# A change to a kernel

A Trainium2 kernel in raw Bass. Each change is traced through the code before it is run; then its result is given, and at the end why.

## The inputs

From the reference program:

~~~python
D_MODEL = 1024
BATCH = 1
SEQ = 512
DEPTH = 1
HEAD_DIM = 64
SB_WIDTH = D_MODEL // 2
N_HEADS_SB = SB_WIDTH // HEAD_DIM
DSA_WIDTH = D_MODEL // 2
N_HEADS_DSA = DSA_WIDTH // HEAD_DIM
KV_DIM = HEAD_DIM
IDX_HEADS = 8
IDX_DIM = 64
INDEX_TOPK_MAX = 256
BLOCK_Q = 128
REL_BUCKETS = 32
REL_MAX_DIST = 128
N_EXPERTS = 16
N_GROUPS = 4
EXPERTS_PER_GROUP = N_EXPERTS // N_GROUPS
TOP_K = 2
D_EXPERT = D_MODEL // 2
N_MOD = 6
EPS = 1e-6
IN_SIZES = [SB_WIDTH, SB_WIDTH, SB_WIDTH,
            DSA_WIDTH, KV_DIM, KV_DIM,
            IDX_HEADS * IDX_DIM, IDX_DIM, IDX_HEADS,
            D_MODEL, D_MODEL]
N_IN = int(sum(IN_SIZES))
IN_OFFSETS = [int(o) for o in np.cumsum(IN_SIZES)[:-1]]
kernel_name = "hybrid_stickbreak_dsa_grouped_moe_adaln"
_drawn_inputs = setup_inputs
def setup_inputs(seed: int = 0) -> dict:
    key = jax.random.key(seed)
    ks = jax.random.split(key, 20)
    f32 = jnp.float32
    nrm = lambda k, shape, s: jax.random.normal(k, shape, f32) * s
    return {
        "x": nrm(ks[0], (BATCH, SEQ, D_MODEL), 1.0),
        "c": nrm(ks[1], (BATCH, D_MODEL), 1.0),
        "w_ada": nrm(ks[2], (DEPTH, D_MODEL, N_MOD * D_MODEL), 0.5 * D_MODEL ** -0.5),
        "b_ada": nrm(ks[3], (DEPTH, N_MOD * D_MODEL), 0.02),
        "norm1_g": 1.0 + nrm(ks[4], (DEPTH, D_MODEL), 0.02),
        "w_in": nrm(ks[5], (DEPTH, D_MODEL, N_IN), D_MODEL ** -0.5),
        "q_norm_g": 1.0 + nrm(ks[6], (DEPTH, HEAD_DIM), 0.02),
        "k_norm_g": 1.0 + nrm(ks[7], (DEPTH, KV_DIM), 0.02),
        "rel_bias": nrm(ks[8], (REL_BUCKETS, N_HEADS_DSA), 0.5),
        "w_o_a": nrm(ks[9], (DEPTH, SB_WIDTH, D_MODEL), SB_WIDTH ** -0.5),
        "w_o_b": nrm(ks[10], (DEPTH, DSA_WIDTH, D_MODEL), DSA_WIDTH ** -0.5),
        "w_out": nrm(ks[11], (DEPTH, D_MODEL, D_MODEL), D_MODEL ** -0.5),
        "norm2_g": 1.0 + nrm(ks[12], (DEPTH, D_MODEL), 0.02),
        "router_w": nrm(ks[13], (D_MODEL, N_EXPERTS), D_MODEL ** -0.5),
        "router_b": nrm(ks[14], (N_EXPERTS,), 0.01),
        "w_gate": nrm(ks[15], (DEPTH, N_EXPERTS, D_MODEL, D_EXPERT), D_MODEL ** -0.5),
        "w_up": nrm(ks[16], (DEPTH, N_EXPERTS, D_MODEL, D_EXPERT), D_MODEL ** -0.5),
        "w_down": nrm(ks[17], (DEPTH, N_EXPERTS, D_EXPERT, D_MODEL), D_EXPERT ** -0.5),
    }
def setup_inputs(seed=0):
    import zlib
    import numpy as np
    out = dict(_drawn_inputs(seed))
    spreads = {}
    factors = {'norm1_g': 5.329,
     'q_norm_g': 8.0,
     'k_norm_g': 8.0,
     'rel_bias': 3.441,
     'norm2_g': 3.106,
     'router_b': 3.045}
    for name, (base, spread) in spreads.items():
        noise = np.random.default_rng([zlib.crc32(name.encode()), seed]).standard_normal(out[name].shape)
        drawn = base * np.exp(spread * noise) if base else spread * noise
        out[name] = __import__('jax').numpy.asarray(drawn.astype(out[name].dtype))
    for name, factor in factors.items():
        out[name] = (out[name] * factor).astype(out[name].dtype)
    return out
~~~

## The kernel

This version passes the check below. Parts that the changes do not touch are left out, as marked.

~~~python
from contextlib import ExitStack
import numpy as np
import concourse.bass as bass
from concourse import mybir
F32 = mybir.dt.float32
F32R = mybir.dt.float32r
BF16 = mybir.dt.bfloat16
I32 = mybir.dt.int32
ALU = mybir.AluOpType
ACT = mybir.ActivationFunctionType
AX = mybir.AxisListType
P = 128
D = 1024
S = 512
KD = D // P
NT = S // P
DH = 64
HEADS = 8
HW = HEADS * DH
# ... lines 20 to 24 left out
EPS = 1e-6
BUCKETS = 32
BUCKET_DIST = 128
BIAS_LEN = 640
# ... lines 29 to 34 left out
C_QA, C_KA, C_VA, C_QB = 0, HW, 2 * HW, 3 * HW
C_KVB = 4 * HW
C_QI = C_KVB + 2 * DH
C_KI = C_QI + HW
C_WI = C_KI + DH
C_GA = C_WI + HEADS
KVW = 2 * DH + HEADS
C_GB = C_GA + D
RAW = 4
SPL = 3
CH = 2048
EC = 6
E_RAW = 6
E_SPL = 4
# ... lines 49 to 56 left out
def hybrid_layer(nc, x, c, w_ada, b_ada, norm1_g, w_in, q_norm_g, k_norm_g, rel_bias, w_o_a, w_o_b,
                 w_out, norm2_g, router_w, router_b, w_gate, w_up, w_down, onehot, out):
    mod_d = nc.dram_tensor("mod_scratch", [2, 1, 2 * D], F32, kind="Internal").ap()
    bias_d = nc.dram_tensor("bias_scratch", [HEADS, BIAS_LEN], F32, kind="Internal").ap()
    BASE = 16640
# ... lines 62 to 68 stand in the diff
    act_lo = at("act_lo", [KD, S], F32R, 96)
    g_a = at("gate_a", [KD, S], F32, 16)
    g_b = at("gate_b", [KD, S], F32, 64)
    h2_hi = act_hi[:, :, :].rearrange("p k s -> p (k s)").rearrange("p (t d) -> p t d", t=NT)
    h2_lo = act_lo[:, :, :].rearrange("p k s -> p (k s)").rearrange("p (t d) -> p t d", t=NT)
    xres = at("xres", [NT, D], F32, 112)
# ... lines 75 to 84 left out
    va = at("va", [NT, HW], F32, 160)
    kiT = at("kiT", [S], F32, 168)
    kbT = at("kbT", [S], F32, 170)
    vb = at("vb", [NT, P], F32, 172)
    oh_sb = at("oh_sb", [BIAS_LEN], F32, 128)
# ... lines 90 to 100 stand in the diff
    ab = [at(f"ab{i}", [2, S - P * i], F32, 187 + (0, 4, 7, 9)[i]) for i in range(NT)]
    rel = at("relu_tmp", [2, S], F32, 197)
    lrow = [at(f"lrow{i}", [2, S], F32, 182 + 4 * i) for i in range(2)]
# ... lines 104 to 136 left out
    def tiny(name, shape, dt=F32):
        kb = small[0]
        n = int(np.prod(shape)) * (2 if dt == BF16 else 4)
        small[0] = kb + (n + 31) // 32 * 32 / 1024
        return at(name, shape, dt, kb)
    ident = tiny("ident", [P])
    ones = tiny("ones", [P])
    negones = tiny("negones", [P])
    negtri = tiny("negtri", [P])
    before = tiny("before", [P])
    identb = tiny("identb", [P], BF16)
    neg_ge = tiny("neg_ge", [P], BF16)
    neg_gt = tiny("neg_gt", [P], BF16)
# ... lines 150 to 155 stand in the diff
    epsc = tiny("epsc", [1])
    wi = tiny("wi", [NT, HEADS])
    st = tiny("st", [NT, 10])
# ... lines 159 to 167 left out
    with ExitStack() as ctx:
        psum = ctx.enter_context(nc.psum_tensor("ps", [P, 8, 512], F32))
        ps = [psum[:, i, :] for i in range(8)]
        zt = [psum[:, 0:2, :], psum[:, 2:4, :]]
        sd = psum[:, 5:7, :]
        def sem(name):
            return ctx.enter_context(nc.semaphore(name))
        wk = w_in[0].rearrange("(c k p) n -> c p k n", k=4, p=P)
        def cols(buf, n0, n1, nk=4):
            return buf[:, :].rearrange("p (k n) -> p k n", k=nk)[:, :, n0:n1]
        chunks = []
        def add_w(name, pieces, nk=4):
            chunks.append((name, nk, pieces))
        def add_in(name, col):
            for h in range(2):
# ... lines 183 to 203 stand in the diff
        wk8 = w_in[0].rearrange("(k p) n -> p k n", p=P)
        for g in range(8):
            add_w(f"g{g}", [(0, 256, wk8[:, :, C_GA + 256 * g:C_GA + 256 * g + 256])], 8)
# ... lines 207 to 215 left out
        N_RAW = len(chunks)
        first = {}
        for n, ch in enumerate(chunks):
# ... lines 219 to 244 stand in the diff
        pool_chain = sem("pool_chain")
        dve_chain = sem("dve_chain")
        act_chain = sem("act_chain")
        sc_ready = sem("sc_ready")
# ... lines 249 to 255 stand in the diff
        oa_ps, oa_hi, oa_sp = sem("oa_ps"), sem("oa_hi"), sem("oa_sp")
        side_ps, side_sb = sem("side_ps"), sem("side_sb")
        score_ok, score_cut = sem("score_ok"), sem("score_cut")
        mask_ready = sem("mask_ready")
        l_ps, l_sb, p_exp, p_norm, pT_ps, pT_sb = (
            sem(n) for n in ("l_ps", "l_sb", "p_exp", "p_norm", "pT_ps", "pT_sb"))
# ... lines 262 to 265 left out
        h2T_ps, h2T_sb, r_ps, r_exp, r_sel, pos_ps, route_ok = (
            sem(n) for n in ("h2T_ps", "h2T_sb", "router_ps", "router_exp", "route_sel", "pos_ps", "route_ok"))
        r_lg = sem("router_logits")
        sel_ready, hg_ps, hg_hi, hg_sp, g_ps, u_ps, silu_ok, hid_ok, hidT_ps, hidT_h, hidT_sp = (
            sem(n) for n in ("sel_ready", "hg_ps", "hg_hi", "hg_split", "gate_ps", "up_ps", "silu_ok", "hid_ok",
                             "hidT_ps", "hidT_hi", "hidT_split"))
        st_x1, idx_ok, y_sb, scat = sem("st_x1"), sem("slot_index"), sem("y_scaled"), sem("scattered")
# ... lines 273 to 279 stand in the diff
        SEGS += [("wo0", 0, False), ("wo1", 1, False)]
        seg_at = {name: n for n, (name, _, _) in enumerate(SEGS)}
        def seg_done(name, m):
            return 4 * seg_at[name] + m + 1
        def half_before(name):
            half = SEGS[seg_at[name]][1]
            return 4 * sum(1 for _, h, _ in SEGS[:seg_at[name]] if h == half)
        def bank(name, m):
            return ps[4 * SEGS[seg_at[name]][1] + m]
# ... lines 289 to 300 stand in the diff
        HP = HEADS // 2
        STEPS = [(hp, i) for hp in range(HP) for i in range(NT - 1, -1, -1)]
        def sp_tile(hp, i):
# ... lines 304 to 317 left out
        def _(sp):
            sp.dma_start(c_col[:, :], c[0].rearrange("(k p) -> p k", p=P),
                         allow_slow_non_contiguous=True).then_inc(ld_c, 16)
            def load(n):
                if raw_prev[n] is not None:
                    sp.wait_ge(chunk_split, raw_prev[n] + 1)
                name, nk, pieces = chunks[n]
# ... lines 325 to 335 stand in the diff
            dv = w_down[0].rearrange("e (c k p) d -> e c p k d", k=2, p=P)
            def load_e(z, r, src, nk, e, h):
                sp.dma_start(e_raw[r][:, :].rearrange("p (k n) -> p k n", k=nk),
                             src[bass.ds(e, 1), h].rearrange("a p k n -> (a p) k n")).then_inc(e_in[r], 16)
# ... lines 340 to 376 left out
        def _(pool):
            n_chain = [0]
            def link(ins):
                n_chain[0] += 1
                ins.then_inc(pool_chain, 1)
                pool.wait_ge(pool_chain, n_chain[0])
# ... lines 383 to 394 stand in the diff
            link(pool.memset(negones[:, :], -1.0))
            link(pool.memset(negtri[:, :], -1.0))
            tri(negtri, 0.0, ALU.is_ge, 0, 1, -1)
            link(pool.memset(before[:, :], 1.0))
            tri(before, 0.0, ALU.is_gt, 0, -1, 1)
            link(pool.memset(neg_ge[:, :], BIG_NEG))
# ... lines 401 to 407 stand in the diff
                      allow_small_or_imprecise_dtypes=True).then_inc(const_ready, 1)
            pool.dma_start(qkg[:, 0:DH], q_norm_g.partition_broadcast(P).rearrange("p a d -> p (a d)")).then_inc(ld_small, 16)
            pool.dma_start(qkg[:, DH:2 * DH], k_norm_g.partition_broadcast(P).rearrange("p a d -> p (a d)")).then_inc(ld_small, 16)
            pool.dma_start(rw[:, :, :], router_w.rearrange("(k p) e -> p k e", p=P)).then_inc(ld_small, 16)
            pool.dma_start(rb[:, :], router_b.partition_broadcast(P)).then_inc(ld_small, 16)
            pool.wait_ge(bias_sb, 1)
            pool.dma_start(bias_d, bv_sb[0:HEADS, :]).then_inc(st_bias, 16)
            def toep_load(half, signal):
# ... lines 416 to 424 stand in the diff
                    pool.wait_ge(evac[0], half_before("ada1") + 4)
                    pool.dma_start(mod_d[0], modrow[0:1, :]).then_inc(st_mod, 16)
            pool.wait_ge(evac[1], half_before("ada2") + 4)
            pool.dma_start(mod_d[1], modrow[0:1, :]).then_inc(st_mod, 16)
            for i in range(1, NT):
                pool.wait_ge(score_ok, HEADS * i)
                cut = score[(i - 1) % 2][:, P * i:P * i + P]
                pool.affine_select(out=cut, in_=cut, compare_op=ALU.is_ge, fill=FUTURE, base=0,
                                   pattern=[[-1, P]], channel_multiplier=1).then_inc(score_cut, 1)
# ... lines 434 to 470 left out
        def _(pe):
            def split_ready(n):
                pe.wait_ge(chunk_split, n + 1)
            def three(o, a, b, start, stop):
                pe.matmul(o, a[0], b[1], start=start, stop=False)
                pe.matmul(o, a[1], b[0], start=False, stop=False)
                return pe.matmul(o, a[0], b[0], start=False, stop=stop)
            def wpart(w, k, n0, n1):
                s_ = spl_slot[w]
                return (w_hi[s_][:, 512 * k + n0:512 * k + n1], w_lo[s_][:, 512 * k + n0:512 * k + n1])
            def seg(name, X, between=None):
                stationary = SEGS[seg_at[name]][2]
                if half_before(name):
                    pe.wait_ge(evac[SEGS[seg_at[name]][1]], half_before(name))
                raws = first[name]
                for ci, n in enumerate(raws):
                    split_ready(n)
                    if ci and between:
                        between()
                    for m in range(4):
                        for k in range(4):
                            kk = 4 * ci + k
                            go, end = ci == 0 and k == 0, ci == len(raws) - 1 and k == 3
                            xs = slice(0, S) if stationary else slice(P * m, P * m + P)
                            xx = tuple(part[:, kk, xs] for part in X)
                            if stationary:
                                last = three(bank(name, m)[:, :], wpart(w_of[n], k, P * m, P * m + P), xx, go, end)
                            else:
                                last = three(bank(name, m)[:, :], xx, wpart(w_of[n], k, 0, 512), go, end)
                        if ci == len(raws) - 1:
                            last.then_inc(seg_ready, 1)
                        elif m == 3:
                            last.then_inc(w_used, 1)
            def ada_seg(part):
                name = f"ada{part}"
                if half_before(name):
                    pe.wait_ge(evac[SEGS[seg_at[name]][1]], half_before(name))
                pe.wait_ge(chunk_split, first[name][-1] + 1)
# ... lines 509 to 552 stand in the diff
            seg("qi", H, lambda: ada_seg(2))
            def head(t, h, c0, c1):
                o = DH * (h % 2)
# ... lines 556 to 569 left out
            def suffix(m):
                hp, i = STEPS[m]
                pe.wait_ge(sp_ready, m + 1)
                for r in range(2):
# ... lines 574 to 577 left out
                    last = pe.matmul(zt[m % 2][:, r, 0:P], identb[:, :], neg_ge[:, :], start=False, stop=True,
                                     skip_group_check=True)
# ... lines 580 to 592 left out
            def side_task(kind, a, hp):
# ... lines 594 to 597 left out
                if kind == "idx":
                    for r in range(2):
                        last = pe.matmul(sd[:, r, 0:P * (a + 1)], head(qiT, 2 * hp + r, P * a, P * a + P),
                                         kiT[DH * r:DH * r + DH, 0:P * (a + 1)], start=True, stop=True,
                                         skip_group_check=True)
# ... lines 603 to 611 left out
            def gates_to(end):
                while n_fill[0] < min(end, 128):
                    t = n_fill[0]
                    n_fill[0] += 1
                    b, kk = t // 8, t % 8
                    n = first[f"g{b // 2}"][0]
                    s_ = spl_slot[w_of[n]]
# ... lines 619 to 775 left out
            def down(X, z0, z):
# ... lines 777 to 779 left out
                for h in range(2):
                    pe.wait_ge(e_split, z + h + 1)
                    s_ = (z0 + h) % E_SPL
# ... lines 783 to 838 left out
        def _(act):
            n_chain = [0]
            def link(ins):
                n_chain[0] += 1
                ins.then_inc(act_chain, 1)
                act.wait_ge(act_chain, n_chain[0])
            def high(n):
                w = w_of[n]
                act.wait_ge(raw_in[raw_slot[n]], fill[n])
                if spl_prev[w] is not None:
                    act.wait_ge(*used[spl_prev[w]])
                nk = chunks[n][1]
                top = max(b for _, b, _ in chunks[n][2])
                act.activation(cols(w_hi[spl_slot[w]], 0, top, nk), cols(raw[raw_slot[n]], 0, top, nk), ACT.Copy
# ... lines 853 to 881 stand in the diff
                for m in range(4):
                    act.wait_ge(seg_ready, seg_done(name, m))
# ... lines 884 to 892 stand in the diff
                    act.activation(modrow[0:1, 512 * m:512 * m + 512], bank(name, m)[0:1, :], ACT.Copy
                                   ).then_inc(evac[SEGS[seg_at[name]][1]], 1)
            act.wait_ge(seg_ready, seg_done("misc", 0))
            act.activation(kiT[:, :], bank("misc", 0)[:, :], ACT.Copy).then_inc(evac[1], 1)
            for r in range(2):
                act.wait_ge(seg_ready, seg_done("misc", 1 + r))
                kv = bank("misc", 1 + r)[:, 0:2 * KVW].rearrange("p (t n) -> p t n", t=2)
                rows = slice(2 * r, 2 * r + 2)
                for c_ in range(2):
# ... lines 902 to 919 stand in the diff
            high(next(todo))
            seg_copy("ka", kaT)
# ... lines 922 to 927 stand in the diff
            n_side = [0]
            def side_task(kind, a, hp):
                n = n_side[0]
# ... lines 931 to 988 left out
            def exps(p):
# ... lines 990 to 992 left out
                for r in range(2):
                    c_ = 2 * (p % 2) + r
                    act.activation(lrow[p % 2][:, r, 0:w], lrow[p % 2][:, r, 0:w], ACT.Exp, scale=-1.0,
                                   bias=nmax[:, c_:c_ + 1],
                                   accum_out=rsum[:, c_:c_ + 1]).then_inc(p_exp, 1)
# ... lines 998 to 1088 left out
            for tt in range(NT):
                act.wait_ge(r_lg, 1)
                act.activation(comb[:, tt, :], comb[:, tt, :], ACT.Exp, bias=nmax[:, tt:tt + 1],
                               accum_out=rsum[:, tt:tt + 1]).then_inc(r_exp, 1)
# ... lines 1093 to 1145 left out
        def _(dve):
            n_chain = [0]
            def link(ins):
                n_chain[0] += 1
                ins.then_inc(dve_chain, 1)
                dve.wait_ge(dve_chain, n_chain[0])
            def low(n):
# ... lines 1153 to 1155 left out
                s_ = spl_slot[w]
                hi, lo, r = (cols(t, 0, top, chunks[n][1]) for t in (w_hi[s_], w_lo[s_], raw[raw_slot[n]]))
                dve.tensor_tensor(lo, r, hi.bitcast(F32), ALU.subtract).then_inc(chunk_split, 1)
            def ada_step(n):
                part, k = int(chunks[n][0][3]), n_ada[0] % KD
                n_ada[0] += 1
                if k == 0:
                    dve.wait_ge(ld_bada[part], 16)
                dve.wait_ge(raw_in[raw_slot[n]], fill[n])
                a = acc[part % 2][:, :]
                dve.scalar_tensor_tensor(out=a, in0=raw[raw_slot[n]][:, :], scalar=sc_col[:, k:k + 1], in1=a,
# ... lines 1167 to 1213 stand in the diff
            dve.tensor_reduce(st[:, :, :], qk_sq[:, :, :, :], AX.X, ALU.add).then_inc(qk_var, 1)
            dve.wait_ge(qk_sd, 1)
            link(dve.reciprocal(st[:, :, :], st[:, :, :]))
            for tt in range(NT):
                link(dve.tensor_tensor(qkn[:, tt], qkn[:, tt], st[:, tt, :].unsqueeze(2).broadcast_to([P, 10, DH]), ALU.mult))
            dve.wait_ge(ld_small, 64)
            for tt in range(NT):
                dve.tensor_tensor(qkn[:, tt, 0:8], qkn[:, tt, 0:8],
                                  qkg[:, 0:DH].unsqueeze(1).broadcast_to([P, 8, DH]), ALU.mult)
# ... lines 1223 to 1229 stand in the diff
                dve.wait_ge(z_soft, m + 1)
                link(dve.scalar_tensor_tensor(out=t[:, :, :], in0=zt[m % 2][:, :, 0:S - P * i], scalar=0.0, in1=t[:, :, :],
                                              op0=ALU.max, op1=ALU.add))
# ... lines 1233 to 1293 left out
            def rows(p):
# ... lines 1295 to 1563 left out
~~~

## The check

Each version is built for the chip and then run in the instruction-level simulator with its race detector on. The run must end, and the outputs must be finite and agree with the reference within bounds. A version can fail by a data race, a semaphore race, a deadlock, NaN or inf, wrong values, a read of memory that it has not written, or a refusal by the build. The simulator fills memory that was never written with NaN and refuses most reads of bytes that still belong to an earlier tile. The race detector takes semaphore waits and drains, with what follows from them, as order. Queue order serves between TensorE's matmuls and transposes, except in the row-tile case below; on another engine it does not order a compute instruction's write after an earlier compute instruction's read, whatever the distance. It also counts as data races, when nothing orders them, two engines on one PSUM bank and 32-partition quadrant, reads included; two matmuls from different row tiles of one tiling mode into one bank and quadrant; and two Pool instructions in which different Q7 cores both read or both write the same 16 partitions, the cores being counted from each operand's start partition. A wait on an engine's compute instruction covers its earlier compute instructions. Most reads of SBUF or PSUM bytes last written under another tensor's name are refused, padding included.

## Change 1, to the kernel above

~~~diff
--- before.py
+++ after.py
@@ -62,7 +62,7 @@
     def at(name, shape, dt, kb):
         assert BASE + kb * 1024 + int(np.prod(shape[1:])) * (2 if dt == BF16 else 4) <= 229368
         return nc.alloc_sbuf_tensor_at(name, [P] + shape, dt, offset=BASE + int(kb * 1024))
-    raw = [at(f"raw{i}", [CH], F32, 8 * i) for i in range(RAW)]
+    raw = [at(f"raw{i}", [CH], F32, 8 * i) for i in range(RAW)] + [at(f"raw_early{i}", [CH], F32, 152 + 8 * i) for i in range(2)]
     w_hi = [at(f"w_hi{i}", [CH], F32R, 32 + 16 * i) for i in range(SPL)]
     w_lo = [at(f"w_lo{i}", [CH], F32R, 40 + 16 * i) for i in range(SPL)]
     act_hi = at("act_hi", [KD, S], F32R, 80)
@@ -90,11 +90,12 @@
     rel_sb = at("rel_sb", [HEADS], F32, 131)
     bv_sb = at("bv_sb", [BIAS_LEN], F32, 132)
     acc = [at(f"acc{i}", [2 * D], F32, 174 + 8 * i) for i in range(2)]
-    hn = [at(f"hn{i}", [D], F32, 182 + 4 * i) for i in range(2)]
+    xT = at("xT", [KD, S], F32, 136)
+    hfull = at("hfull", [4, S], F32, 190)
+    accm = [at(f"accm{i}", [S], F32, 198 + 2 * i) for i in range(2)]
+    junk1 = [at(f"junk1{i}", [D], F32, 144 + 4 * i) for i in range(2)]
+    bgrow = at("bgrow", [P], F32, 135)
     modrow = at("modrow", [2 * D], F32, 190)
-    shift1 = at("shift1", [D], F32, 190)
-    amp1 = at("amp1", [D], F32, 194)
-    g1row = at("g1row", [D], F32, 198)
     qk_sq = at("qk_sq", [NT, 10, DH], F32, 152)
     sp_late = [[at(f"sp{i}{b}", [2, S - P * i], F32, 174 + b * 3 + (i == 2)) for b in range(2)] for i in (2, 3)]
     sp_soon = [at(f"sp{i}", [2, S - P * i], F32, 180 + 4 * i) for i in range(2)]
@@ -150,6 +151,8 @@
     iota = tiny("iota", [P])
     c_col = tiny("c_col", [KD])
     sc_col = tiny("sc_col", [KD])
+    bg = tiny("bg", [3, KD])
+    mod1 = tiny("mod1", [2, KD])
     qkg = tiny("qkg", [2 * DH])
     rw = tiny("rw", [KD, N_EXP])
     rb = tiny("rb", [N_EXP])
@@ -183,21 +186,38 @@
                 add_w(name, [(0, 512, wk[h][:, :, col:col + 512])])
         ada = w_ada[0].rearrange("(k p) n -> k p n", p=P)
         ada_list = [(f"ada{part}", 1, [(0, 2 * D, ada[k][:, part * 2 * D:(part + 1) * 2 * D].unsqueeze(1))])
-                    for part in range(3) for k in range(KD)]
-        chunks += ada_list[:KD]
-        for h in range(2):
-            add_w("misc", [(0, 2 * DH, wk[h][:, :, C_KVB:C_KVB + 2 * DH]),
-                           (2 * DH, 2 * DH + HEADS, wk[h][:, :, C_WI:C_WI + HEADS]),
-                           (KVW, KVW + DH, wk[h][:, :, C_KI:C_KI + DH]),
-                           (KVW + DH, KVW + 2 * DH, wk[h][:, :, C_KI:C_KI + DH])])
-        add_in("qb", C_QB)
+                    for part in (1, 2) for k in range(KD)]
+        PARTS = [(0,), (1,), (2, 3), (4, 5), (6, 7)]
+        MQW = KVW + 2 * DH + HW
+        def add_mq(ks):
+            nk = len(ks)
+            rows = w_in[0][P * ks[0]:P * ks[0] + P * nk].rearrange("(k p) n -> p k n", p=P)
+            add_w("mq", [(0, 2 * DH, rows[:, :, C_KVB:C_KVB + 2 * DH]),
+                         (2 * DH, KVW, rows[:, :, C_WI:C_WI + HEADS]),
+                         (KVW, KVW + DH, rows[:, :, C_KI:C_KI + DH]),
+                         (KVW + DH, KVW + 2 * DH, rows[:, :, C_KI:C_KI + DH]),
+                         (KVW + 2 * DH, MQW, rows[:, :, C_QB:C_QB + HW])], nk)
+        def add_mod(ks):
+            n, a = P * len(ks), P * ks[0]
+            step = KD // len(ks)
+            for c0 in range(0, KD, step):
+                rows = w_ada[0][P * c0:P * c0 + P * step].rearrange("(k p) n -> p k n", p=P)
+                add_w("ad0", [(0, n, rows[:, :, D + a:D + a + n]), (n, 2 * n, rows[:, :, a:a + n])], step)
+        add_mq(PARTS[0])
+        add_mod(PARTS[0])
+        add_mod(PARTS[1])
+        add_mq(PARTS[1])
+        for ks in PARTS[2:]:
+            add_mod(ks)
+            add_mq(ks)
+        N_EARLY = len(chunks)
         add_in("qa", C_QA)
         add_in("ka", C_KA)
         add_in("qi", C_QI)
         add_in("va", C_VA)
-        mixed, rest = chunks[:KD], ada_list[KD:]
-        for ch, n in zip(chunks[KD:], (1, 2, 2, 2, 2, 2, 2, 2, 1, 0, 0, 0)):
-            mixed += [ch] + rest[:n]
+        mixed, rest = chunks[:N_EARLY], ada_list
+        for ch, n in zip(chunks[N_EARLY:], (0, 0, 4, 4, 3, 5, 0, 0)):
+            mixed += rest[:n] + [ch]
             rest = rest[n:]
         chunks = mixed
         N_PROJ = len(chunks)
@@ -219,26 +239,28 @@
             first.setdefault(ch[0], []).append(n)
         w_of = {}
         for n, ch in enumerate(chunks):
-            if not ch[0].startswith("ada"):
+            if not ch[0].startswith("ad"):
                 w_of[n] = len(w_of)
         N_W = len(w_of)
         W_PROJ = w_of[N_PROJ]
-        raw_slot = [n % RAW if n < N_PROJ else (n - N_PROJ) % 2 for n in range(N_RAW)]
+        raw_slot = [n % (RAW + 2) if n < N_EARLY else (n - N_EARLY) % RAW if n < N_PROJ else (n - N_PROJ) % 2
+                    for n in range(N_RAW)]
         spl_slot = [w % SPL if w < W_PROJ else (w - W_PROJ) % 2 for w in range(N_W)]
         raw_prev = [max([m for m in range(n) if raw_slot[m] == raw_slot[n]], default=None) for n in range(N_RAW)]
         spl_prev = [max([v for v in range(w) if spl_slot[v] == spl_slot[w]], default=None) for w in range(N_W)]
-        slot_count, fill = [0] * RAW, []
+        slot_count, fill = [0] * (RAW + 2), []
         for n, ch in enumerate(chunks):
             slot_count[raw_slot[n]] += 16 * len(ch[2])
             fill.append(slot_count[raw_slot[n]])
-        raw_in = [sem(f"raw_in{i}") for i in range(RAW)]
+        raw_in = [sem(f"raw_in{i}") for i in range(RAW + 2)]
         chunk_split = sem("chunk_split")
         hi_ready = sem("hi_ready")
         w_used = sem("w_used")
-        ld_x, ld_c, ld_rows, ld_small, ld_rel = (sem(n) for n in ("ld_x", "ld_c", "ld_rows", "ld_small", "ld_rel"))
+        ld_x = [sem(f"ld_x_tile{i}") for i in range(NT)]
+        ld_c, ld_bg, ld_small, ld_rel = (sem(n) for n in ("ld_c", "ld_bias_gain", "ld_small", "ld_rel"))
         ld_toepA, ld_toepB, ld_x2, ld_g1, ld_r2, ld_g2 = (
             sem(n) for n in ("ld_toepA", "ld_toepB", "ld_x2", "ld_gate1", "ld_rows2", "ld_gate2"))
-        ld_bada = [sem(f"ld_bada{i}") for i in range(3)]
+        ld_bada = {part: sem(f"ld_bada{part}") for part in (1, 2)}
         gate_ps, gate_sb, gate_sig = sem("gates_ps"), sem("gates_sb"), sem("gates_sig")
         st_bias, st_mod, st_out = sem("st_bias"), sem("st_mod"), sem("st_out")
         const_ready = sem("const_ready")
@@ -249,7 +271,10 @@
         bias_ps, bias_sb = sem("bias_ps"), sem("bias_sb")
         seg_ready = sem("seg_ready")
         evac = [sem("evac_low"), sem("evac_high")]
-        h_ss, h_rs, h_rows, hT_ps, hT_hi, hT_sp = (sem(n) for n in ("h_ss", "h_rs", "h_rows", "hT_ps", "hT_hi", "hT_sp"))
+        ident_ok, eps_ok, bg_sb = sem("ident_ok"), sem("eps_ok"), sem("bias_gain_sb")
+        h_ss, h_sd, h_rows, xT_ps, xT_dve, xT_act, hT_hi, hT_sp = (
+            sem(n) for n in ("h_ss", "h_sd", "h_rows", "xT_ps", "xT_by_dve", "xT_by_act", "hT_hi", "hT_sp"))
+        mod1_ps, mod1_sb, h_dve, h_act = (sem(n) for n in ("mod1_ps", "mod1_sb", "h_by_dve", "h_by_act"))
         qk_var, qk_sd, qk_norm = sem("qk_var"), sem("qk_sd"), sem("qk_norm")
         z_ps, z_soft, sp_ready, s_ps, a_ready = (
             sem(n) for n in ("z_ps", "z_soft", "sp_ready", "s_ps", "a_ready"))
@@ -273,7 +298,7 @@
         tab_ok, ws_ps, posm_ok = sem("slot_table"), sem("slot_ps"), sem("posm_ok")
         e_in = [sem(f"expert_in{i}") for i in range(E_RAW)]
         e_top, e_split, e_used = sem("expert_hi"), sem("expert_split"), sem("expert_used")
-        SEGS = [("ada0", 0, None), ("misc", 1, None), ("qb", 0, False), ("qa", 1, True), ("ada1", 0, None),
+        SEGS = [("misc", 1, None), ("qb", 0, False), ("qa", 1, True), ("ada1", 0, None),
                 ("ka", 1, True), ("ada2", 1, None), ("qi", 0, True), ("va", 1, False)]
         for half in range(2):
             SEGS += [(f"oa{half}", 0, True), (f"ob{half}", 1, True)]
@@ -289,12 +314,12 @@
         used, n_used = [], 0
         for n, ch in enumerate(chunks):
             name = ch[0]
-            if name[:3] == "ada":
+            if name[:2] == "ad":
                 continue
             if name[0] == "g":
                 used.append((gate_ps, 2 * int(name[1]) + 2))
-            elif n == first[name][-1] or name == "misc":
-                used.append((seg_ready, seg_done(name, 3)))
+            elif n == first[name][-1]:
+                used.append((seg_ready, seg_done("qb" if name == "mq" else name, 3)))
             else:
                 n_used += 1
                 used.append((w_used, n_used))
@@ -325,11 +350,10 @@
                 r = raw_slot[n]
                 for a, b, src in pieces:
                     sp.dma_start(cols(raw[r], a, b, nk), src).then_inc(raw_in[r], 16)
-            for n in range(3):
-                load(n)
-            sp.dma_start(xres[:, :, :], x[0].rearrange("(t p) d -> p t d", p=P)).then_inc(ld_x, 16)
-            sp.dma_start(g1row[:, :], norm1_g.partition_broadcast(P).rearrange("p a d -> p (a d)")).then_inc(ld_rows, 16)
-            for n in range(3, N_RAW):
+            xv = x[0].rearrange("(t p) d -> p t d", p=P)
+            for tt in range(NT):
+                sp.dma_start(xres[:, tt], xv[:, tt]).then_inc(ld_x[tt], 16)
+            for n in range(N_RAW):
                 load(n)
             gv = w_gate[0].rearrange("e (c k p) f -> e c p k f", k=4, p=P)
             uv = w_up[0].rearrange("e (c k p) f -> e c p k f", k=4, p=P)
@@ -383,12 +407,14 @@
             def tri(t, fill, op, base, cm, step):
                 link(pool.affine_select(out=t[:, :], in_=t[:, :], compare_op=op, fill=fill, base=base,
                                         pattern=[[step, P]], channel_multiplier=cm))
-            link(pool.memset(acc[0][:, :], 0.0))
-            pool.dma_start(acc[0][0:1, :], b_ada[:, 0:2 * D]).then_inc(ld_bada[0], 16)
             pool.dma_start(oh_sb[0:BUCKETS, :], onehot).then_inc(ld_rel, 16)
             pool.dma_start(rel_sb[0:BUCKETS, :], rel_bias).then_inc(ld_rel, 16)
+            pool.dma_start(bgrow[0:2 * KD, :], b_ada[0, 0:2 * D].rearrange("(r p) -> r p", p=P)).then_inc(ld_bg, 16)
+            pool.dma_start(bgrow[2 * KD:3 * KD, :], norm1_g[0].rearrange("(r p) -> r p", p=P)).then_inc(ld_bg, 16)
             link(pool.memset(ident[:, :], 0.0))
-            tri(ident, 1.0, ALU.not_equal, 0, 1, -1)
+            pool.affine_select(out=ident[:, :], in_=ident[:, :], compare_op=ALU.not_equal, fill=1.0, base=0,
+                               pattern=[[-1, P]], channel_multiplier=1).then_inc(ident_ok, 1)
+            pool.memset(epsc[:, :], EPS).then_inc(eps_ok, 1)
             link(pool.memset(identb[:, :], 0.0))
             tri(identb, 1.0, ALU.not_equal, 0, 1, -1)
             link(pool.memset(ones[:, :], 1.0))
@@ -401,7 +427,6 @@
             tri(neg_ge, 0.0, ALU.is_ge, 0, 1, -1)
             link(pool.memset(neg_gt[:, :], BIG_NEG))
             tri(neg_gt, 0.0, ALU.is_gt, 0, -1, 1)
-            link(pool.memset(epsc[:, :], EPS))
             pool.iota(iota[:, :], pattern=[[1, P]], base=0, channel_multiplier=0,
                       allow_small_or_imprecise_dtypes=True).then_inc(const_ready, 1)
             pool.iota(tid[:, :], pattern=[[P, NT]], base=0, channel_multiplier=1,
@@ -416,9 +441,6 @@
                 pool.dma_start(toep[half][:, :, :], bass.AP(tensor=bias_d.tensor, offset=1 + 4 * half * BIAS_LEN,
                                                             ap=[[1, P], [BIAS_LEN, 4], [1, S]])).then_inc(signal, 16)
             for part in (1, 2):
-                if part == 1:
-                    pool.wait_ge(hT_ps, 2 * NT)
-                pool.wait_ge(seg_ready, seg_done("ada0", 3))
                 link(pool.memset(acc[part % 2][:, :], 0.0))
                 pool.dma_start(acc[part % 2][0:1, :], b_ada[:, part * 2 * D:(part + 1) * 2 * D]).then_inc(ld_bada[part], 16)
                 if part == 2:
@@ -509,44 +531,90 @@
                 for m in range(4):
                     pe.matmul(bank(name, m)[:, :], ones[:, :], acc[part % 2][:, 512 * m:512 * m + 512],
                               start=True, stop=True).then_inc(seg_ready, 1)
-            pe.wait_ge(const_ready, 1)
             pe.wait_ge(ld_rel, 32)
             pe.matmul(ps[6][0:HEADS, 0:512], rel_sb[0:BUCKETS, :], oh_sb[0:BUCKETS, 0:512], start=True, stop=True)
             pe.matmul(ps[7][0:HEADS, 0:BIAS_LEN - 512], rel_sb[0:BUCKETS, :], oh_sb[0:BUCKETS, 512:BIAS_LEN],
                       start=True, stop=True).then_inc(bias_ps, 1)
-            ada_seg(0)
+            pe.wait_ge(ident_ok, 1)
+            pe.wait_ge(ld_bg, 32)
+            pe.matmul(ps[7][:, 256:256 + 3 * KD], bgrow[0:3 * KD, :], ident[0:3 * KD, 0:3 * KD], start=True, stop=True
+                      ).then_inc(bias_ps, 1)
+            def x_turned(tt, k, dst):
+                return pe.transpose(ps[dst][:, P * tt:P * tt + P], xres[:, tt, P * k:P * k + P], ident[:, :])
             for tt in range(NT):
                 pe.wait_ge(h_rows, tt + 1)
-                for g in range(2):
-                    n = 2 * tt + g
-                    if n == 0:
-                        pe.wait_ge(bias_sb, 1)
-                    if n >= 4:
-                        pe.wait_ge(hT_sp, n - 3)
-                    for k in range(4):
-                        last = pe.transpose(ps[4 + n % 4][:, P * k:P * k + P],
-                                            hn[tt % 2][:, 512 * g + P * k:512 * g + P * k + P], ident[:, :])
-                    last.then_inc(hT_ps, 1)
-            pe.wait_ge(hT_sp, 2 * NT)
+                if tt == 0:
+                    pe.wait_ge(bias_sb, 1)
+                for k in range(KD - 1):
+                    last = x_turned(tt, k, k)
+            last.then_inc(xT_ps, 1)
+            def mod1_direct(u):
+                n = first["ad0"][u]
+                pe.wait_ge(raw_in[raw_slot[n]], fill[n])
+                for j in range(2):
+                    for k in range(KD):
+                        a = 2 * P * k + P * j
+                        last = pe.matmul(ps[7][:, 8 * u + j:8 * u + j + 1], raw[raw_slot[n]][:, a:a + P], sc_col[:, k:k + 1],
+                                         start=(k == 0), stop=(k == KD - 1))
+                last.then_inc(mod1_ps, 1)
+            def mod1_sums(u):
+                split_ready(first["ad0"][2 * u - 1])
+                for j in range(4):
+                    last = pe.matmul(ps[7][:, 8 * u + j:8 * u + j + 1], accm[u % 2][:, P * j:P * j + P], ones[:, 0:1],
+                                     start=True, stop=True)
+                last.then_inc(mod1_ps, 1)
             H = (act_hi, act_lo)
-            pe.wait_ge(evac[1], half_before("misc"))
-            ma, mb = first["misc"]
-            split_ready(mb)
-            def misc_group(o, n0, n1, tt):
-                for kk in range(KD):
-                    w = w_of[(ma, mb)[kk // 4]]
-                    if tt is None:
-                        last = three(o, wpart(w, kk % 4, n0, n1), tuple(x_[:, kk, :] for x_ in H), kk == 0, kk == KD - 1)
-                    else:
-                        last = three(o, tuple(x_[:, kk, P * tt:P * tt + P] for x_ in H), wpart(w, kk % 4, n0, n1),
-                                     kk == 0, kk == KD - 1)
-                return last
-            misc_group(bank("misc", 0)[:, :], KVW, KVW + 2 * DH, None).then_inc(seg_ready, 1)
+            def mq_part(u):
+                ks = PARTS[u]
+                n = first["mq"][u]
+                w = w_of[n]
+                s_ = spl_slot[w]
+                wide = CH // len(ks)
+                split_ready(n)
+                final = u == len(PARTS) - 1
+                def wp(i, n0, n1):
+                    return w_hi[s_][:, wide * i + n0:wide * i + n1], w_lo[s_][:, wide * i + n0:wide * i + n1]
+                b0 = bank("misc", 0)
+                for i, kk in enumerate(ks):
+                    pe.wait_ge(hT_sp, kk + 1)
+                    if kk == 0:
+                        pe.wait_ge(xT_dve, 3)
+                    last = three(b0[:, :], wp(i, KVW, KVW + 2 * DH), tuple(x_[:, kk, :] for x_ in H), kk == 0, kk == KD - 1)
+                if final:
+                    last.then_inc(seg_ready, 1)
+                for tt in range(NT):
+                    if u == 0 and tt == 2:
+                        pe.wait_ge(xT_act, 4)
+                    o = bank("misc", 1 + tt // 2)[:, KVW * (tt % 2):KVW * (tt % 2) + KVW]
+                    for i, kk in enumerate(ks):
+                        xh, xl = (x_[:, kk, P * tt:P * tt + P] for x_ in H)
+                        wh, wl = wp(i, 0, KVW)
+                        pe.matmul(o, xh, wl, start=(kk == 0 and tt % 2 == 0), stop=False, skip_group_check=True)
+                        pe.matmul(o, xl, wh, start=False, stop=False, skip_group_check=True)
+                        last = pe.matmul(o, xh, wh, start=False, stop=(kk == KD - 1), skip_group_check=True)
+                    if final and tt % 2:
+                        last.then_inc(seg_ready, 1 + tt // 2)
+                for m in range(4):
+                    if m == 2 and 2 <= u + 1 < len(PARTS):
+                        mod1_sums(u + 1)
+                    for i, kk in enumerate(ks):
+                        last = three(bank("qb", m)[:, :], tuple(x_[:, kk, P * m:P * m + P] for x_ in H),
+                                     wp(i, KVW + 2 * DH, MQW), kk == 0, kk == KD - 1)
+                    if final:
+                        last.then_inc(seg_ready, 1)
+                if not final:
+                    last.then_inc(w_used, 1)
+            pe.wait_ge(sc_ready, 1)
+            mod1_direct(0)
+            pe.wait_ge(xT_dve, 1)
             for tt in range(NT):
-                last = misc_group(bank("misc", 1 + tt // 2)[:, KVW * (tt % 2):KVW * (tt % 2) + KVW], 0, KVW, tt)
-                if tt % 2:
-                    last.then_inc(seg_ready, 1 + tt // 2)
-            seg("qb", H)
+                last = x_turned(tt, KD - 1, KD - 2)
+            last.then_inc(xT_ps, 1)
+            mod1_direct(1)
+            pe.wait_ge(const_ready, 1)
+            for u in range(len(PARTS)):
+                mq_part(u)
+            pe.wait_ge(mod1_sb, len(PARTS))
             seg("qa", H)
             ada_seg(1)
             seg("ka", H)
@@ -853,29 +921,43 @@
                                ).then_inc(hi_ready, 1)
             act.wait_ge(ld_c, 16)
             act.activation(sc_col[:, :], c_col[:, :], ACT.Silu).then_inc(sc_ready, 1)
-            act.wait_ge(bias_ps, 1)
-            act.activation(bv_sb[0:HEADS, 0:512], ps[6][0:HEADS, 0:512], ACT.Copy)
-            act.activation(bv_sb[0:HEADS, 512:BIAS_LEN], ps[7][0:HEADS, 0:BIAS_LEN - 512], ACT.Copy).then_inc(bias_sb, 1)
-            act.wait_ge(ld_x, 16)
+            act.preload_act_table_set("sqrt_and_others")
+            act.wait_ge(eps_ok, 1)
             for tt in range(NT):
-                act.activation(hn[tt % 2][:, :], xres[:, tt, :], ACT.Square, accum_out=st[:, tt, 0:1]).then_inc(h_ss, 1)
-                if tt < NT - 1:
-                    act.wait_ge(h_ss, tt + 1)
-            act.wait_ge(h_ss, NT)
-            act.wait_ge(const_ready, 1)
-            act.activation(st[:, :, 1:2], st[:, :, 0:1], ACT.Sqrt, bias=epsc[:, 0:1], scale=1.0 / D).then_inc(h_rs, 1)
+                act.wait_ge(ld_x[tt], 16)
+                act.activation(junk1[tt % 2][:, :], xres[:, tt, :], ACT.Square, accum_out=st[:, tt, 0:1]).then_inc(h_ss, 1)
+                act.wait_ge(h_ss, tt + 1)
+                act.activation(st[:, tt, 1:2], st[:, tt, 0:1], ACT.Sqrt, bias=epsc[:, 0:1], scale=1.0 / D).then_inc(h_sd, 1)
             raws = [n for n in range(N_RAW) if n in w_of]
             todo = iter(raws)
-            for _ in range(2):
+            def x_copy(k, src, n):
+                act.wait_ge(xT_ps, n)
+                act.activation(xT[:, k, :], ps[src][:, :], ACT.Copy).then_inc(xT_act, 1)
+            def h_high(u):
+                ks = PARTS[u]
+                act.wait_ge(mod1_sb, u + 1)
+                if len(ks) == 2:
+                    k = ks[1]
+                    act.wait_ge(xT_dve, 3)
+                    act.wait_ge(xT_act, 4)
+                    act.activation(hfull[:, k % 4, :], xT[:, k, :], ACT.Identity, bias=mod1[:, 0, k:k + 1],
+                                   scale=mod1[:, 1, k:k + 1]).then_inc(h_act, 1)
+                act.wait_ge(h_dve, u + 1)
+                act.activation(act_hi[:, ks[0], :], hfull[:, ks[0] % 4, :], ACT.Copy).then_inc(hT_hi, 1)
+                if len(ks) == 2:
+                    act.wait_ge(h_act, u - 1)
+                    act.activation(act_hi[:, ks[1], :], hfull[:, ks[1] % 4, :], ACT.Copy).then_inc(hT_hi, 1)
+            high(next(todo))
+            for k in (1, 2, 3):
+                x_copy(k, k, 1)
+            h_high(0)
+            x_copy(KD - 1, KD - 2, 2)
+            high(next(todo))
+            h_high(1)
+            for u in range(2, len(PARTS)):
                 high(next(todo))
-            for m in range(2):
-                act.wait_ge(seg_ready, seg_done("ada0", m))
-                act.activation(shift1[:, 512 * m:512 * m + 512], bank("ada0", m)[:, :], ACT.Copy).then_inc(evac[0], 1)
-            for n in range(2 * NT):
-                act.wait_ge(hT_ps, n + 1)
-                tt, g = n // 2, n % 2
-                act.activation(act_hi[:, 4 * g:4 * g + 4, P * tt:P * tt + P],
-                               ps[4 + n % 4][:, :].rearrange("p (k s) -> p k s", k=4), ACT.Copy).then_inc(hT_hi, 1)
+                h_high(u)
+            high(next(todo))
             high(next(todo))
             def seg_copy(name, dst, scale=1.0):
                 half = SEGS[seg_at[name]][1]
@@ -884,9 +966,7 @@
                     act.activation(dst[:, m, :], bank(name, m)[:, :], ACT.Copy, scale=scale).then_inc(evac[half], 1)
             def mod_rows(part):
                 name = f"ada{part}"
-                if part == 1:
-                    act.wait_ge(h_rows, NT)
-                else:
+                if part == 2:
                     act.wait_ge(st_mod, 16)
                 for m in range(4):
                     act.wait_ge(seg_ready, seg_done(name, m))
@@ -902,18 +982,13 @@
                     act.activation(vb[:, rows, DH * c_:DH * c_ + DH], kv[:, :, DH:2 * DH], ACT.Copy)
                     act.activation(qkn[:, rows, 8 + c_, :], kv[:, :, 0:DH], ACT.Copy)
                 act.activation(wi[:, rows, :], kv[:, :, 2 * DH:KVW], ACT.Copy).then_inc(evac[1], 1 + r)
-            high(next(todo))
-            high(next(todo))
-            high(next(todo))
             for m in range(4):
                 act.wait_ge(seg_ready, seg_done("qb", m))
                 act.activation(qkn[:, m, 0:8, :].rearrange("p h d -> p (h d)"), bank("qb", m)[:, :], ACT.Copy
                                ).then_inc(evac[0], 1)
             high(next(todo))
-            act.wait_ge(qk_var, 1)
-            act.activation(st[:, :, :], st[:, :, :], ACT.Sqrt, bias=epsc[:, 0:1], scale=1.0 / DH).then_inc(qk_sd, 1)
+            act.wait_ge(st_bias, 16)
             high(next(todo))
-            act.wait_ge(st_bias, 16)
             seg_copy("qa", qaT, SCALE)
             high(next(todo))
             mod_rows(1)
@@ -922,6 +997,8 @@
             high(next(todo))
             mod_rows(2)
             high(next(todo))
+            act.wait_ge(qk_var, 1)
+            act.activation(st[:, :, :], st[:, :, :], ACT.Sqrt, bias=epsc[:, 0:1], scale=1.0 / DH).then_inc(qk_sd, 1)
             seg_copy("qi", qiT)
             high(next(todo))
             act.preload_act_table_set("natural_log_exp_and_others")
@@ -1167,47 +1244,85 @@
                                          op0=ALU.mult, op1=ALU.add).then_inc(chunk_split, 1)
                 dve.wait_ge(chunk_split, n + 1)
             n_ada = [0]
-            dve.wait_ge(sc_ready, 1)
             todo = iter(range(N_RAW))
             def raw_chunks(count):
                 for _ in range(count):
                     n = next(todo, None)
                     if n is not None:
                         low(n) if n in w_of else ada_step(n)
-            raw_chunks(KD)
-            dve.wait_ge(h_rs, 1)
-            link(dve.reciprocal(st[:, :, 1:2], st[:, :, 1:2]))
-            dve.wait_ge(ld_rows, 16)
-            for m in range(2, 4):
-                dve.wait_ge(seg_ready, seg_done("ada0", m))
-                a = 512 * (m - 2)
-                dve.scalar_tensor_tensor(out=amp1[:, a:a + 512], in0=bank("ada0", m)[:, :], scalar=1.0,
-                                         in1=g1row[:, a:a + 512], op0=ALU.add, op1=ALU.mult).then_inc(evac[0], 1)
-            dve.wait_ge(evac[0], 4)
+            dve.wait_ge(bias_ps, 2)
+            dve.tensor_copy(bv_sb[0:HEADS, 0:512], ps[6][0:HEADS, 0:512])
+            dve.tensor_copy(bv_sb[0:HEADS, 512:BIAS_LEN], ps[7][0:HEADS, 0:BIAS_LEN - 512])
+            dve.tensor_copy(bg[:, :, :].rearrange("p a k -> p (a k)"), ps[7][:, 256:256 + 3 * KD]).then_inc(bias_sb, 1)
+            dve.wait_ge(bias_sb, 1)
+            link(dve.tensor_scalar(bg[:, 1, :], bg[:, 1, :], 1.0, None, ALU.add))
             for tt in range(NT):
-                if tt >= 2:
-                    dve.wait_ge(hT_ps, 2 * (tt - 1))
-                link(dve.scalar_tensor_tensor(out=hn[tt % 2][:, :], in0=xres[:, tt, :], scalar=st[:, tt, 1:2],
-                                              in1=amp1[:, :], op0=ALU.mult, op1=ALU.mult))
-                dve.tensor_tensor(hn[tt % 2][:, :], hn[tt % 2][:, :], shift1[:, :], ALU.add).then_inc(h_rows, 1)
-                if tt >= 1:
-                    for g in range(2):
-                        n = 2 * (tt - 1) + g
-                        dve.wait_ge(hT_hi, n + 1)
-                        dst = act_lo[:, 4 * g:4 * g + 4, P * (tt - 1):P * tt]
-                        dve.tensor_tensor(dst, ps[4 + n % 4][:, :].rearrange("p (k s) -> p k s", k=4),
-                                          act_hi[:, 4 * g:4 * g + 4, P * (tt - 1):P * tt].bitcast(F32), ALU.subtract
-                                          ).then_inc(hT_sp, 1)
-                if tt == 1:
-                    raw_chunks(1)
-            for g in range(2):
-                n = 2 * (NT - 1) + g
-                dve.wait_ge(hT_hi, n + 1)
-                dve.tensor_tensor(act_lo[:, 4 * g:4 * g + 4, P * (NT - 1):S],
-                                  ps[4 + n % 4][:, :].rearrange("p (k s) -> p k s", k=4),
-                                  act_hi[:, 4 * g:4 * g + 4, P * (NT - 1):S].bitcast(F32), ALU.subtract
+                dve.wait_ge(h_sd, tt + 1)
+                link(dve.reciprocal(st[:, tt, 1:2], st[:, tt, 1:2]))
+                dve.tensor_scalar(xres[:, tt, :], xres[:, tt, :], st[:, tt, 1:2], None, ALU.mult).then_inc(h_rows, 1)
+            raw_chunks(1)
+            dve.wait_ge(xT_ps, 1)
+            for k in (6, 4, 5):
+                dve.tensor_copy(xT[:, k, :], ps[k][:, :]).then_inc(xT_dve, 1)
+            def mod1_cols(u):
+                ks = PARTS[u]
+                dve.wait_ge(mod1_ps, u + 1)
+                for i, k in enumerate(ks):
+                    last = dve.scalar_tensor_tensor(out=mod1[:, 1, k:k + 1], in0=ps[7][:, 8 * u + i:8 * u + i + 1],
+                                                    scalar=bg[:, 1, k:k + 1], in1=bg[:, 2, k:k + 1], op0=ALU.add,
+                                                    op1=ALU.mult)
+                if u < 2:
+                    next(todo)
+                    last.then_inc(chunk_split, 1)
+                a, b = ks[0], ks[-1] + 1
+                dve.tensor_tensor(mod1[:, 0, a:b], ps[7][:, 8 * u + len(ks):8 * u + 2 * len(ks)], bg[:, 0, a:b], ALU.add
+                                  ).then_inc(mod1_sb, 1)
+            def h_full(u):
+                k = PARTS[u][0]
+                dve.wait_ge(mod1_sb, u + 1)
+                if k == 1:
+                    dve.wait_ge(xT_act, 1)
+                if k == 2:
+                    dve.wait_ge(xT_act, 2)
+                if k >= 4:
+                    dve.wait_ge(xT_dve, 3)
+                src = xT[:, k, :] if k else ps[0][:, :]
+                dve.tensor_scalar(hfull[:, k % 4, :], src, mod1[:, 1, k:k + 1], mod1[:, 0, k:k + 1], ALU.mult, ALU.add
+                                  ).then_inc(h_dve, 1)
+            def h_low(k):
+                dve.wait_ge(hT_hi, k + 1)
+                dve.tensor_tensor(act_lo[:, k, :], hfull[:, k % 4, :], act_hi[:, k, :].bitcast(F32), ALU.subtract
                                   ).then_inc(hT_sp, 1)
-            raw_chunks(first["ka"][0] + 1 - KD - 1)
+            def mod1_step(u):
+                for c_ in range(2):
+                    n = next(todo)
+                    dve.wait_ge(raw_in[raw_slot[n]], fill[n])
+                    for q in range(4):
+                        w_ = raw[raw_slot[n]][:, 512 * q:512 * q + 512]
+                        k = 4 * c_ + q
+                        if k == 0:
+                            link(dve.tensor_scalar(accm[u % 2][:, :], w_, sc_col[:, 0:1], None, ALU.mult))
+                        else:
+                            last = dve.scalar_tensor_tensor(out=accm[u % 2][:, :], in0=w_, scalar=sc_col[:, k:k + 1],
+                                                            in1=accm[u % 2][:, :], op0=ALU.mult, op1=ALU.add)
+                            if q < 3:
+                                link(last)
+                    last.then_inc(chunk_split, 1)
+                    dve.wait_ge(chunk_split, n + 1)
+            for u in range(2):
+                mod1_cols(u)
+                h_full(u)
+                h_low(u)
+            raw_chunks(1)
+            dve.wait_ge(sc_ready, 1)
+            for u in range(2, len(PARTS)):
+                mod1_step(u)
+                raw_chunks(1)
+                mod1_cols(u)
+                h_full(u)
+                for k in PARTS[u]:
+                    h_low(k)
+            raw_chunks(first["va"][0] - N_EARLY)
             dve.wait_ge(evac[0], half_before("ada1"))
             qv = qkn[:, :, :, :].rearrange("p t h d -> p (t h d)")
             link(dve.tensor_tensor(qk_sq[:, :, :, :].rearrange("p t h d -> p (t h d)"), qv, qv, ALU.mult))
@@ -1223,7 +1338,7 @@
                 last = dve.tensor_tensor(qkn[:, tt, 8:10], qkn[:, tt, 8:10],
                                          qkg[:, DH:2 * DH].unsqueeze(1).broadcast_to([P, 2, DH]), ALU.mult)
             last.then_inc(qk_norm, 1)
-            raw_chunks(first["g0"][0] - first["ka"][0])
+            raw_chunks(2)
             def softplus(m):
                 hp, i = STEPS[m]
                 t = sp_tile(hp, i)
~~~

### Trace

Step 1, the hunks in order.
- `raw` gains `raw_early0/1` at 152 and 160 KiB.
- `hn`, `shift1`, `amp1`, `g1row` go. `xT` (136–152), `hfull` (190–198), `accm` (198–202), `junk1` (144–152) and `bgrow` (135) come.
- Tiny tiles `bg` and `mod1` are added.
- The chunk list is rebuilt: five "mq" chunks, eight "ad0" chunks, then the projections with `ada1`/`ada2` interleaved.
- `raw_slot` uses six slots for n < 13, then four; `raw_in` has six semaphores.
- `ld_x` becomes four semaphores; `ld_bg`, `ident_ok`, `eps_ok`, `xT_*`, `mod1_*` and `h_*` are added.
- `SEGS` loses `ada0`; `used` treats all "mq" but the last as `w_used`.
- SP loads x per tile, then all chunks.
- Pool drops the `acc[0]` fill for part 0 and two waits, and loads `bgrow`.
- PE gets the bias/gain turn in bank 7, the x transposes in banks 0–6, `mod1_direct`, `mod1_sums` and `mq_part`.
- ACT gets early squares, `x_copy` and `h_high`; the qk Sqrt moves later.
- DVE gets `mod1_cols`, `h_full`, `h_low` and `mod1_step`.

Step 2, chunk numbers. mq0 is n=0; ad0 for k=0 is n=1 (`step` = 8); ad0 for k=1 is n=2; mq is n=3. Then come 4, 5 (ad0, `step` = 4), 6 (mq), 7, 8, 9, 10, 11, 12, so `N_EARLY` = 13. `first["ad0"]` is [1,2,4,5,7,8,10,11]. `first["ad0"][2 * u - 1]` for u = 2, 3, 4 gives 5, 8, 11, the second chunk of each pair.

Step 3, does DVE keep `chunk_split` in chunk order? `raw_chunks(1)` does n=0 (value 1). `mod1_cols(0)` and `mod1_cols(1)` take n=1 and n=2 (values 2, 3). The next `raw_chunks(1)` does n=3 (value 4). `mod1_step(2)` does 4 and 5 (6), then n=6 (7). The last trip ends at n=12 with value 13. Counts agree.

Step 4, may slot 1 be refilled while PE still reads chunk 1 directly? Chunk 7 goes to slot 1 and waits `chunk_split` ≥ 2. That increment follows `dve.wait_ge(mod1_ps, u + 1)`, which PE raises on its last matmul of `mod1_direct(0)`. Ordered.

Step 5, segment counts. The last `mq_part` adds 1, then 1 (tt=1), then 2 (tt=3): `misc` takes 1 to 4. The four `qb` increments give 5 to 8, which matches `seg_done` with `misc` at 0 and `qb` at 1. The split slots of the five mq chunks are 0, 1, 2, 0, 1; the fourth `high` waits `w_used` ≥ 1, raised at the end of `mq_part(0)`. No cycle there.

Step 6, SBUF overlaps. `junk1` shares bytes with `xT[:, 4:8]`. ACT's squares precede `h_sd`, and DVE waits `h_sd` for all four tiles before it writes `xT`. ACT's own `xT[:, 7]` write comes behind `xT_ps`, which follows `h_rows` and so every square. `hfull[0]` is rewritten at k=4: DVE's `h_low(0)` read is behind its later `chunk_split` waits in `mod1_step`, and ACT's read is covered by `hT_hi`. `accm[0]` at u=4 is rewritten after `mod1_ps` ≥ 3, past PE's `mod1_sums(2)`. `modrow` shares bytes with `hfull`; its first write waits for the `ada1` segment, which follows DVE's splits of later chunks.

Step 7, banks 0–6. PE transposes k = 0..6 into banks 0..6 after `bias_sb`. For k = 7 it reuses bank 6 after `pe.wait_ge(xT_dve, 1)`, and DVE copies k=6 first (`for k in (6, 4, 5)`). Bank 4 is overwritten in `mq_part(0)` after `xT_dve` ≥ 3, which also covers bank 5. Bank 6 is next written at tt=2 behind `xT_act` ≥ 4. Bank 0 is read by `h_full(0)` and rewritten after `hT_sp` ≥ 1. Banks 1–3 are released by the same `xT_act` wait. All close.

Step 8, bank 7. The bias/gain result there is read by DVE before `bias_sb`, and PE waits on `bias_sb` before the transposes, so `mod1_direct(0)` is clear of that read. What separates `mod1_direct(1)` from DVE's read of `mod1_direct(0)`'s result?
PE's stream is: `mod1_direct(0)` (writes `ps[7][:, 0:2]`, raises `mod1_ps` to 1), `pe.wait_ge(xT_dve, 1)`, four transposes into bank 6, then `mod1_direct(1)`, which writes `ps[7][:, 8:10]` after waiting only for `raw_in[2]`.
DVE's stream is: `wait_ge(xT_ps, 1)`, copies of k = 6, 4, 5, then `mod1_cols(0)` with `wait_ge(mod1_ps, 1)` and reads of `ps[7][:, 0:1]` and `ps[7][:, 1:2]`.

Step 9, looking for an edge that closes it. `xT_dve` ≥ 1 is raised by the first copy, ahead of `mod1_cols(0)`, and says nothing of later DVE work. Chunk 2 is the first fill of slot 2, so its load waits on no `chunk_split`. `mod1_sb` is waited by PE only after all `mq_part` calls. In the other direction DVE waits for `mod1_ps` ≥ 1, not 2. So nothing orders the PE writes of `mod1_direct(1)` against the DVE reads of `mod1_cols(0)`. Columns 0–1 and 8–9 are disjoint, but both accesses cover all 128 partitions of one bank. The Trainium skill's PSUM page says disjoint columns of one bank and quadrant still collide between two engines, and asks for semaphore guards by bank and quadrant. The check counts this as a data race.

Step 10, the later trips in bank 7. `mod1_sums(2)` waits `chunk_split` ≥ 6, raised by DVE after `mod1_cols(1)`. `mod1_sums(3)` waits for 9 and `mod1_sums(4)` for 12, each past the preceding `mod1_cols`. These are ordered, so the hole is only between `mod1_direct(1)` and `mod1_cols(0)`.

Step 11, operand legality and progress. `bgrow[0:24]` with `ident[0:24, 0:24]` contracts over 24 partitions. `mod1_cols` takes one PSUM input, with SBUF scalar and SBUF in1. `hfull`, `accm` and `bg` are all written before being read. PE's wait for `xT_act` ≥ 4 needs `xT_ps` ≥ 2, raised earlier on PE, and ACT's `h_high(0)` needs only `mod1_sb` 1 and `h_dve` 1. No cycle or refusal shows. The `toep` addresses and other lines are left out and are not judged.

Step 12, weighing. The one fault found is the unordered pair on bank 7. It exists on every schedule as a missing edge, early in the kernel, and no build refusal or deadlock was found ahead of it. The forecast is a data race reported between PE's `mod1_direct(1)` matmuls and DVE's `mod1_cols(0)` reads.

Verdict before the run: it fails with a data race (chance of passing: 6 in 100).

### Result

The version failed with a data race.

~~~text
PsumBankConflict: PSUM bank conflict (core 0): DVE READ(ps) and the earlier PE WRITE(ps) both use PSUM bank 7, partitions 0-31, and nothing orders them: the earlier instruction is PE instruction #58 and engine DVE is only synchronized with PE instructions through #47.
Prior Instruction I-1100 :  PE Matmult out=[dt.float32@ps_set+3592:[[4096, 128], [1, 1]]] in=[dt.float32@sc_col_159_set+6:[[8, 128], [1, 1]], dt.float32@raw2_51_set+1536:[[2048, 128], [1, 128]]] start_tensor_calc=False stop_tensor_calc=False tile_size=(128, 128) tile_position=(0, 0) 
Current Instruction I-6323 : DVE TensorScalarPtr wait:S[mod1_ps]>=1 out=[dt.float32@mod1_161_set+8:[[16, 128], [1, 1]]] in=[dt.float32@ps_set+3584:[[4096, 128], [1, 1]], dt.float32@bg_160_set+8:[[24, 128], [1, 1]], dt.float32@bg_160_set+16:[[24, 128], [1, 1]]] op0=AluOpType.add reverse0=False op1=AluOpType.mult reverse1=False apply_transpose=False is_tensor_scalar_addr=False is_scalar_tensor_tensor=True is_tensor_tensor_scan=False negate_second_output=False  update:S[chunk_split]++1
~~~

## Trying a fix

Steps 8 and 9 found this fault. PE's write at `ps_set+3592` is column 8 of bank 7, from `raw2` in `mod1_direct(1)`; DVE's read at 3584 is column 0, in `mod1_cols(0)`. PE needs a wait for `mod1_sb` ≥ 1, which follows both of that call's bank reads.

~~~diff
--- before.py
+++ after.py
@@ -611,4 +611,5 @@
                 last = x_turned(tt, KD - 1, KD - 2)
             last.then_inc(xT_ps, 1)
+            pe.wait_ge(mod1_sb, 1)
             mod1_direct(1)
             pe.wait_ge(const_ready, 1)
~~~

The `mod1_sb` increment sits on the last instruction of `mod1_cols(0)`, so the wait covers every DVE read of bank 7 before PE writes it again. DVE needs only `xT_ps` 1 and `mod1_ps` 1 to get there, both raised earlier on PE, so no cycle arises; no count changes. Later bank 7 uses recount as ordered. The remaining risk is a second fault in left-out lines, such as overlapping addresses, hidden by this early stop. Chance of passing: 83 in 100.

The patched version deadlocked.

~~~text
DeadlockException: Deadlock detected!
simulate(): machine quiescent with 56 timeline(s) still parked — deadlock:
  core 0 I-3079: parked on DeviceAcquire { device: Engine { engine: PE, component: WAIT_STAGE }, role: OTHER, parts: DeviceParts { mask: 65535, mode: 0 } }
  core 0 I-3079: parked on SemWait { wait: SyncWait { sync_type: semaphore, id: 106, ant_name: Some("chunk_split"), wait_mode: sem_ge_imm, wait_value: Some(53), wait_reg: None }, receive_overhead_ns: 29 }
  core 0 I-3080: parked on DeviceAcquire { device: Engine { engine: PE, component: WAIT_STAGE }, role: OTHER, parts: DeviceParts { mask: 65535, mode: 0 } }
  core 0 I-3081: parked on DeviceAcquire { device: Engine { engine: PE, component: WAIT_STAGE }, role: OTHER, parts: DeviceParts { mask: 65535, mode: 0 } }
[cut]
~~~

### A second try, on top of the first

The first fault is gone: no bank 7 conflict is reported, and a deadlock that it hid now shows. The message, cut after three PE instructions, has I-3079 parked on `chunk_split` ≥ 53, so chunk 52 is never split; likely the last, in left-out lines. The old DVE calls summed to `KD + 1 + (first["ka"][0] - KD) + (first["g0"][0] - first["ka"][0])`, which is `first["g0"][0] + 1`: g0's chunk was included. Now 13 early chunks, `first["va"][0] - N_EARLY` = 22 and `raw_chunks(2)` make 37, and g0 is chunk 37, so one is missing. ACT does not lose it: its highs up to `preload_act_table_set("natural_log_exp_and_others")` recount to 14, five mq, eight projection chunks and g0. The repair can return DVE's missing chunk before the left-out calls; the changed call is where g0 was counted.

~~~diff
--- before.py
+++ after.py
@@ -1340,5 +1340,5 @@
                                          qkg[:, DH:2 * DH].unsqueeze(1).broadcast_to([P, 2, DH]), ALU.mult)
             last.then_inc(qk_norm, 1)
-            raw_chunks(2)
+            raw_chunks(first["g0"][0] + 1 - first["va"][0])
             def softplus(m):
                 hp, i = STEPS[m]
~~~

The call now takes three chunks, va0, va1 and g0, and the DVE total is 38 again, so the unchanged later calls should reach 53. The new risk is order: ACT's high of g0 follows va1 in split slot 0 and waits for PE's va segment, and DVE now waits with it. If left-out PE lines before that segment need later DVE work, a cycle forms; ACT already passed that point in the last run, which does not exclude it. Chance of passing: 77 in 100.

The patched version passed the check.

The pass confirms both edits together; on a chip it was not run. Both cure: `mod1_direct(1)` gives up its overlap with `mod1_cols(0)`, and g0's split returns to the calls before the left-out ones, so those no longer start one chunk early in the list. DVE waiting for `mod1_ps` ≥ 2 in `mod1_cols(0)` is another place; it was not run. "DVE needs only" is false: `bias_ps`, four `h_sd` and `raw_chunks(1)` come first. "38 again" is false: the old total was 37. That the left-out calls reach 53 was guessed.

## Why change 1 failed

The rule comes from the check and the Trainium skill's PSUM page: two engines in one bank and quadrant conflict even at disjoint columns. Before the change PE reused banks 4–7 for its transposes behind `hT_sp`, and the segments' banks behind `evac`, so in the printed lines a reader's semaphore stood between.

The second fault follows another rule. A wait for at least a count ends only if the increments add up to it, and DVE raises `chunk_split` once for each chunk taken from `todo`. Calls with fixed counts share that iterator, so a call that takes one chunk too few makes later calls start one chunk early in the list. Here chunk 52 stayed unsplit; the calls that should have reached it are left out of the print. Before the change the old differences telescoped to include g0; `raw_chunks(2)` broke that sum.

The PSUM page says such overlap raises `PSUM_COLLISION` and can return wrong reads, so a chip is exposed whenever the two coincide; not run there.

The trace in hindsight. Steps 8 and 9 decided the first result, and they hold. Step 12's finding of one fault did not hold: the second run deadlocked. Step 3 stopped its count at n=12, while the diff also replaced `first["g0"][0] - first["ka"][0]` by 2, and no step summed the later calls. The first result could not show this, since the run ended at the bank conflict. The pass of the patched version shows that the left-out lines hide no further fault that this check finds.

To carry over. When small results of several PE steps are packed into one PSUM bank that another engine reads between them, look for an order, in one direction or the other, between each read and each PE write in the same bank and quadrant, whatever the columns: PE may wait for the reader, or the reader for the later PE write. A semaphore raised earlier on the reader's queue does not cover the read. When a change rewrites calls that draw fixed counts from one iterator, sum them from the start down to the next unchanged call, before and after, and compare each sum with the number of the chunk that this call must take first.
